# A change to a kernel

A Trainium2 kernel in Tile for eight cores. Each change is traced through the code before it is run; then its result is given, and at the end why.

## The inputs

From the reference program:

~~~python
D_MODEL = 1024
BATCH = 1
SEQ = 1024
DEPTH = 1
MIX_WIDTH = D_MODEL
HG_WIDTH = MIX_WIDTH // 2
HG_HEAD_DIM = 128
HG_HEADS = HG_WIDTH // HG_HEAD_DIM
GL_WIDTH = MIX_WIDTH - HG_WIDTH
GL_HEADS = 4
GL_DV = GL_WIDTH // GL_HEADS
GL_DK = GL_DV // 2
GL_QK = GL_HEADS * GL_DK
GATE_RANK = 16
GATE_TAU = 16.0
CHUNK = 16
N_GROUPS = 8
EXPERTS_PER_GROUP = 8
N_EXPERTS = N_GROUPS * EXPERTS_PER_GROUP
TOP_K = 2
D_EXPERT = D_MODEL // 2
MOE_BLOCK = 128
DEEPNORM_ALPHA = (2.0 * DEPTH) ** 0.25
DEEPNORM_BETA = (8.0 * DEPTH) ** -0.25
LN_EPS = 1e-5
IN_SPLITS = (HG_WIDTH, HG_WIDTH, HG_WIDTH, HG_WIDTH, GL_QK, GL_QK, GL_WIDTH, GATE_RANK, GL_WIDTH)
IN_COLS = sum(IN_SPLITS)
kernel_name = 'hymba_hgrn2_gla_hmoe_deepnorm'
_drawn_inputs = setup_float32
def setup_float32(seed: int = 0) -> dict:
    key = jax.random.key(0)
    ks = jax.random.split(key, 20)
    L = DEPTH
    f32 = jnp.float32
    def nrm(k, shape, scale):
        return jax.random.normal(k, shape, f32) * scale
    col_scale = jnp.concatenate([jnp.full((n,), DEEPNORM_BETA if i in (2, 6) else 1.0, f32)
                                 for i, n in enumerate(IN_SPLITS)])
    return {
        'x': nrm(ks[0], (BATCH, SEQ, D_MODEL), 1.0),
        'w_in': nrm(ks[1], (L, D_MODEL, IN_COLS), D_MODEL ** -0.5) * col_scale,
        'w_a2': nrm(ks[2], (L, GATE_RANK, GL_QK), GATE_RANK ** -0.5),
        'b_a': nrm(ks[3], (L, GL_QK), 0.1),
        'lb_logits': nrm(ks[4], (L + 1, HG_WIDTH), 0.5),
        'norm_h': 1.0 + nrm(ks[5], (L, HG_WIDTH), 0.02),
        'norm_g': 1.0 + nrm(ks[6], (L, GL_WIDTH), 0.02),
        'w_out': nrm(ks[7], (L, MIX_WIDTH, D_MODEL), MIX_WIDTH ** -0.5 * DEEPNORM_BETA),
        'ln1_g': 1.0 + nrm(ks[8], (L, D_MODEL), 0.02),
        'ln1_b': nrm(ks[9], (L, D_MODEL), 0.02),
        'w_group_router': nrm(ks[10], (L, D_MODEL, N_GROUPS), D_MODEL ** -0.5),
        'w_expert_router': nrm(ks[11], (L, D_MODEL, N_EXPERTS), D_MODEL ** -0.5),
        'w_gate': nrm(ks[12], (L, N_EXPERTS, D_MODEL, D_EXPERT), D_MODEL ** -0.5 * DEEPNORM_BETA),
        'w_up': nrm(ks[13], (L, N_EXPERTS, D_MODEL, D_EXPERT), D_MODEL ** -0.5 * DEEPNORM_BETA),
        'w_down': nrm(ks[14], (L, N_EXPERTS, D_EXPERT, D_MODEL), D_EXPERT ** -0.5 * DEEPNORM_BETA),
        'ln2_g': 1.0 + nrm(ks[15], (L, D_MODEL), 0.02),
        'ln2_b': nrm(ks[16], (L, D_MODEL), 0.02),
    }
def setup_float32(seed=0):
    import zlib
    import numpy as np
    out = dict(_drawn_inputs(seed))
    spreads = {}
    factors = {'w_a2': 2.684,
     'b_a': 6.441,
     'norm_h': 8.0,
     'norm_g': 8.0,
     'ln1_g': 2.947,
     'ln1_b': 2.803,
     'ln2_g': 2.863,
     'ln2_b': 2.858}
    for name, (base, spread) in spreads.items():
        noise = np.random.default_rng([zlib.crc32(name.encode()), seed]).standard_normal(out[name].shape)
        drawn = base * np.exp(spread * noise) if base else spread * noise
        out[name] = __import__('jax').numpy.asarray(drawn.astype(out[name].dtype))
    for name, factor in factors.items():
        out[name] = (out[name] * factor).astype(out[name].dtype)
    return out
def setup_inputs():
    return {k: jnp.asarray(v).astype(jnp.bfloat16) for k, v in setup_float32(0).items()}
~~~

## The kernel

This version passes the check below. Parts that the changes do not touch are left out, as marked.

~~~python
import numpy as np
import concourse.bass as bass
from concourse import mybir
from concourse.replica_groups import get_dma_mask_from_physical, logical_to_physical_core_id
from concourse.libnrt import PhysicalAddress
AXES = ("core_a", "core_b", "hbm")
NC = 8
T, D = 1024, 1024
CE = 64
NB = 2
CAP = 16 * NB
ALPHA = 2.0 ** 0.25
EPS = 1e-5
NMETA = 16
ROW = D + NMETA
BF = mybir.dt.bfloat16
# ... lines 17 to 22 left out
AX = mybir.AxisListType
GROUPS = [list(range(NC))]
# ... lines 25 to 30 left out
def _const_table():
    cols = {}
    parts = []
    def add(name, a):
# ... lines 35 to 41 left out
    add("io8", np.tile(np.arange(8), (128, 1)))
    add("io32m", np.tile(np.arange(CAP) - 256, (128, 1)))
    add("ioCm", np.tile(np.arange(CE) - 256, (128, 1)))
    add("gsub", np.tile(np.repeat(np.arange(8), 8), (128, 1)))
    return np.concatenate(parts, 1).astype(np.float32), cols
def _core_table():
    t = np.zeros((NC, 128, 8), np.float32)
    for c in range(NC):
        hg = c < 4
        t[c, :, 0] = 1.0 if hg else 0.0
        if hg:
            t[c, :, 2] = 128 ** -0.5
        else:
            t[c, :64, 1] = 1.0
            t[c, :64, 2] = 64 ** -0.5
# ... lines 57 to 62 stand in the diff
    ctab, cc = _const_table()
    consts = nc.inline_tensor(ctab.astype(mybir.dt.np(BF)), name="consts_bf")
    cores = nc.inline_tensor(_core_table(), name="core_scalars")
    sp = nc.sync
    V, A, G, PE = nc.vector, nc.scalar, nc.gpsimd, nc.tensor
    x2 = ins["x"][0]
    w_in = ins["w_in"][0]
    from contextlib import ExitStack
    with ExitStack() as es:
        kp = es.enter_context(tc.sbuf_pool(name="keep", bufs=1))
        wp = es.enter_context(tc.sbuf_pool(name="wts", bufs=1))
# ... lines 74 to 78 left out
        def core_col(i):
            return core[:, i:i + 1]
        xa = wp.tile([128, 8, 1024], BF, name="xa", tag="xa")
        w4 = wp.tile([128, 8, 512], BF, name="w4", tag="w4")
        wga = kp.tile([128, 8, 16], BF, name="wga")
        xr = x2.rearrange("(b p) d -> p b d", p=128)
        sp.dma_start(out=ct[:], in_=consts[:, :])
        sp.dma_start(out=xa[:, 0:2, :], in_=xr[:, 0:2, :])
        pid = nc.sync.partition_id()
# ... lines 88 to 96 left out
        sp.dma_start(out=w4[:, :, 128:256], in_=wr(off_f, 128))
        sp.dma_start(out=xa[:, 2:4, :], in_=xr[:, 2:4, :])
        sp.dma_start(out=wga[:], in_=w_in[:, 3072:3088].rearrange("(k p) c -> p k c", p=128))
        pid_sp = off(pid * 1, 0, 7)
        sp.dma_start(out=core[:], in_=cores[bass.ds(pid_sp, 1), :, :].rearrange("o p c -> (o p) c"))
        sp.dma_start(out=w4[:, :, 0:128], in_=wr(off_q, 128))
        sp.dma_start(out=xa[:, 4:6, :], in_=xr[:, 4:6, :])
# ... lines 104 to 107 left out
        sp.dma_start(out=a2r[64:80, :], in_=ins["w_a2"][0, :, bass.ds(off_a, 64)])
        bar = kp.tile([128, 1], BF, name="bar")
        V.memset(bar[:], 0.0)
        sp.dma_start(out=bar[0:64, :], in_=ins["b_a"][0, bass.ds(off_a, 64)].rearrange("(p o) -> p o", o=1))
        lbr = kp.tile([128, 2], BF, name="lbr")
        sp.dma_start(out=lbr[:], in_=ins["lb_logits"][:, bass.ds(off_h, 128)].rearrange("l p -> p l"))
        sp.dma_start(out=xa[:, 6:8, :], in_=xr[:, 6:8, :])
        off_v = off(1024 + h4 * 128 + g * 1536, 0, 3088)
        off_g = off(1536 + h4 * 128 + g * 1552, 0, 3472)
        sp.dma_start(out=w4[:, :, 256:384], in_=wr(off_v, 128))
        sp.dma_start(out=w4[:, :, 384:512], in_=wr(off_g, 128))
        gnr = kp.tile([128, 2], BF, name="gnr")
        sp.dma_start(out=gnr[:, 0:1], in_=ins["norm_h"][0, bass.ds(off_h, 128)].rearrange("(p o) -> p o", o=1))
        sp.dma_start(out=gnr[:, 1:2], in_=ins["norm_g"][0, bass.ds(off_h, 128)].rearrange("(p o) -> p o", o=1))
        off_t = off(pid * 128, 0, 896)
        wrg = kp.tile([128, 8, 8], BF, name="wrg")
        wre = kp.tile([128, 8, 64], BF, name="wre")
# ... lines 125 to 131 stand in the diff
            i = sp.dma_start(out=out, in_=in_)
            if len(chain) >= 4:
                tc.add_manual_dep(i.ins, chain[-4].ins.name,
# ... lines 135 to 143 stand in the diff
                    wdma(wgu[:, j, k:k + 2], ins[n][0, e].rearrange("(p k) f -> p k f", p=128)[:, k:k + 2])
            for k in range(4):
                wdma(wd[:, k], ins["w_down"][0, e, k * 128:(k + 1) * 128, :])
            wts.append((wgu, wd))
        load_expert(0)
        sp.dma_start(out=xm[:], in_=x2[bass.ds(off_t, 128), :])
        sp.dma_start(out=wrg[:], in_=ins["w_group_router"][0].rearrange("(p k) c -> p k c", p=128))
        sp.dma_start(out=wre[:], in_=ins["w_expert_router"][0].rearrange("(p k) c -> p k c", p=128))
        for i, n in enumerate(("ln1_g", "ln1_b")):
            sp.dma_start(out=lnp[:, i, :], in_=ins[n][0, :].rearrange("(p k) -> p k", p=128))
        for i, n in enumerate(("ln1_g", "ln1_b", "ln2_g", "ln2_b")):
            sp.dma_start(out=lnr[i:i + 1, :], in_=ins[n][:, :])
        onesb = kp.tile([128, 128], BF, name="onesb")
# ... lines 157 to 163 stand in the diff
        onesf = kp.tile([128, 128], F32, name="onesf")
        G.memset(onesf[:], 1.0 / D)
        identb, trib = C("ident"), C("tri")
        identf = kp.tile([128, 128], F32, name="identf")
        G.tensor_copy(identf[:], identb)
        warm = kp.tile([128, 1], F32, name="warm")
        A.preload_act_table_set("natural_log_exp_and_others")
        caus = kp.tile([128, 128], U8, name="caus")
        G.tensor_copy(caus[:], C("causal"))
        glam = kp.tile([128, 8, 16], U8, name="glam")
        V.tensor_copy(glam[:], core_col(4).unsqueeze(2).to_broadcast([128, 8, 16]))
        a2 = kp.tile([128, 128], BF, name="a2")
        V.memset(a2[:], 0.0)
# ... lines 177 to 183 stand in the diff
        V.tensor_scalar(lbd[:, 1:2], lbd[:, 1:2], 1.0, None, ALU.add)
# ... lines 185 to 192 stand in the diff
        xT = wp.tile([128, 8, 1024], BF, name="xT", tag="xT")
        with tc.sbuf_pool(name="mix", bufs=1) as mp, tc.psum_pool(name="psA", bufs=1) as pA:
            def H4(name, tag=None, bufs=1, shape=(128, 512), dt=F32):
                return mp.tile(list(shape), dt, name=name, tag=tag or name, bufs=bufs)
            def H2(name, tag=None, bufs=1, shape=(128, 4, 128)):
                return mp.tile(list(shape), BF, name=name, tag=tag or name, bufs=bufs)
            bm = H2("bm")
# ... lines 200 to 207 stand in the diff
                p = pj(name)
                for k in range(8):
                    PE.matmul(p[:], lhsT=w4[:, k, lo:lo + 128], rhs=xT[:, k, ts], start=(k == 0), stop=(k == 7))
                return p
            st = [dict() for _ in range(2)]
            def transposes(h):
                for b in range(4 * h, 4 * h + 4):
                    pt = pA.tile([128, 8, 128], BF, name="pt", tag="pt", bufs=2)
# ... lines 216 to 218 left out
            def qk(h):
# ... lines 220 to 231 left out
                A.activation(s["kpv"][:], p1[:], ACT.Identity, scale=core_col(1), bias=Bhg)
                z = H4("z", bufs=2)
                V.scalar_tensor_tensor(z[:], p1[:], core_col(0), p2s[:], ALU.mult, ALU.add)
                s["z"] = z
            def qproj(h):
                s = st[h]
                pq = proj(0, slice(h * 512, h * 512 + 512), "pq")
                s["q"] = H4("q", bufs=2)
                A.activation(s["q"][:], pq[:], ACT.Identity, scale=core_col(2))
# ... lines 241 to 266 stand in the diff
                    b = 4 * h + n
                    for k in range(8):
                        PE.matmul(pv[:, n, :], lhsT=xT[:, k, b * 128:(b + 1) * 128], rhs=w4[:, k, 256:384], start=(k == 0), stop=(k == 7))
# ... lines 270 to 275 stand in the diff
                ge = H4("ge")
                A.activation(ge[:], gc[:], ACT.Exp, scale=-1.0)
                A.activation(ge[:], ge[:], ACT.Ln, bias=1.0)
# ... lines 279 to 356 stand in the diff
                pss = pA.tile([128, 512], F32, name="pss", tag="pm", bufs=3)
                PE.matmul(pss[:], lhsT=onesb[:], rhs=sq[:], start=True, stop=True)
                og = H4("og")
                V.tensor_tensor(og[:], pof, s["gT"][:], ALU.mult)
                rr = H4("rr")
                A.activation(rr[:], pss[:], ACT.Ln, scale=1.0 / 128, bias=eps[:])
                A.activation(rr[:], rr[:], ACT.Exp, scale=-0.5)
                V.scalar_tensor_tensor(oT[:, 4 * h:4 * h + 4, :].rearrange("p n c -> p (n c)"), og[:], gain[:, 1:2], rr[:], ALU.mult, ALU.mult)
            transposes(0)
            qk(0)
            transposes(1)
# ... lines 368 to 375 stand in the diff
            wrb = mp.tile([128, 8, 72], F32, name="wrb")
            lnpf = kp.tile([128, 2, 8], F32, name="lnpf")
            G.tensor_copy(lnpf[:], lnp[:])
            G.tensor_tensor(wrf[:, :, 0:8], wrg[:], lnpf[:, 0, :].unsqueeze(2).to_broadcast([128, 8, 8]), ALU.mult)
# ... lines 380 to 391 stand in the diff
                A.copy(wcm[:], pcs[:, 0, :])
                G.tensor_tensor(wrf[:], wrf[:], wcm[:].unsqueeze(1).to_broadcast([128, 8, 72]), ALU.subtract)
                idh = kp.tile([128, 2, 128], BF, name="idh")
                a_hi = 1.1875
# ... lines 396 to 408 stand in the diff
        sp.dma_start(out=wout[:], in_=ins["w_out"][0].rearrange("(k p) d -> p k d", p=128))
        load_expert(3)
        rp = es.enter_context(tc.sbuf_pool(name="post", bufs=1))
        load_expert(4, rp)
        def table_after(name, inst):
            p = A.preload_act_table_set(name)
# ... lines 415 to 421 stand in the diff
            inc = co.remote_dma_broadcast_einops(orx[:], oT[:], remote_sem=co.sems[0], rearrange="R P S F -> S P R F")
            co.wait_inc(co.sems[0], inc, acquire=[orx[:]])
        T_ = lambda name, shape, dt=F32, **k: rp.tile(list(shape), dt, name=name, **k)
        def ln_stats(src, pfx):
            sx = T_(pfx + "st", (128, 2, 6))
            for i in range(2):
                V.bn_stats(sx[:, i, :], src(i))
            mv = T_(pfx + "mv", (128, 2))
            V.bn_aggr(mv[:], sx[:].rearrange("p a b -> p (a b)"))
            rs = T_(pfx + "rs", (128, 1))
            A.activation(rs[:], mv[:, 1:2], ACT.Ln, bias=eps[:])
            A.activation(rs[:], rs[:], ACT.Exp, scale=-0.5)
            return mv, rs
        zz = T_("zz", (128, 1024))
        xh = T_("xh", (128, ROW), BF)
        PT = T_("PT", (128, NB, 128), BF)
        xs = T_("xs", (128, NB, ROW), BF)
        xg = T_("xg", (128, NB, ROW), BF)
# ... lines 440 to 446 stand in the diff
            for hf in range(2):
                for k in range(8):
                    PE.matmul(ph[hf][:], lhsT=orx[:, k, :], rhs=wout[:, k, hf * 512:hf * 512 + 512], start=False, stop=(k == 7))
                A.copy(zz[:, hf * 512:hf * 512 + 512], ph[hf][:])
            mv, rs = ln_stats(lambda i: ph[i][:], "l1")
# ... lines 452 to 458 stand in the diff
                    V.tensor_copy(x1T[:, 0:4, :], px[:])
                else:
                    A.copy(x1T[:, 4:8, :], px[:])
            pr = pD.tile([128, 72], F32, name="pr", tag="pr")
            for k in range(8):
                PE.matmul(pr[:], lhsT=x1T[:, k, :], rhs=wrf[:, k, :], start=(k == 0), stop=(k == 7))
# ... lines 465 to 470 stand in the diff
            g8 = T_("g8", (128, 8))
            gi8 = T_("gi8", (128, 8), U32)
            V.max_with_indices(g8[:], gi8[:], lg[:, 0:8])
            gi = T_("gi", (128, 1))
            V.tensor_copy(gi[:], gi8[:, 0:1])
            oh8 = T_("oh8", (128, 8), BF)
            V.tensor_scalar(oh8[:], C("io8"), gi[:], None, ALU.is_equal)
            pp = pD.tile([128, 8], F32, name="pp", tag="pr")
            PE.matmul(pp[:], lhsT=trib, rhs=oh8[:], start=True, stop=True)
# ... lines 480 to 483 left out
            pm = T_("pm", (128, 8))
# ... lines 485 to 491 left out
            ng = T_("ng", (128, 1))
            G.tensor_scalar(ng[:], g8[:, 0:1], -1.0, None, ALU.mult)
            ge = T_("gexp", (128, 8))
            sg = T_("sg", (128, 1))
# ... lines 496 to 508 left out
            V.tensor_tensor(xh[:, 1024:1032], M1[:], M2[:], ALU.add)
            wf = T_("wf", (128, 2))
            V.tensor_scalar(dv[:, 0:1], dv[:, 1:2], 1.0, sg[:], ALU.add, ALU.mult)
            V.reciprocal(wf[:, 0:1], dv[:, 0:1])
            V.tensor_tensor(wf[:, 1:2], wf[:, 0:1], dv[:, 1:2], ALU.mult)
            V.tensor_scalar(M1[:], M1[:], wf[:, 0:1], None, ALU.mult)
            V.scalar_tensor_tensor(xh[:, 1032:1040], M2[:], wf[:, 1:2], M1[:], ALU.mult, ALU.add)
            for b in range(NB):
                lt = P[:, b, :, :].rearrange("p s i -> p (s i)")
# ... lines 518 to 525 stand in the diff
                PE.matmul(pmt[:], lhsT=lt, rhs=xh[:, 1024:ROW], start=True, stop=True)
                V.tensor_copy(xs[:, b, 1024:ROW], pmt[:])
            for b in range(NB):
                ptp = pD.tile([128, 128], BF, name="ptp", tag="ptp")
# ... lines 530 to 558 stand in the diff
                    PE.matmul(pps[:, b, :], lhsT=onesb[:], rhs=xg[:, b2, 1024:1032], start=False, stop=(b2 == b - 1))
            pmb = T_("pmb", (128, NB, 8))
            V.scalar_tensor_tensor(pmb[:], xg[:, :, 1024:1032], -256.0, pps[:], ALU.mult, ALU.add)
            for eh in range(2):
                for b in range(NB):
                    V.tensor_tensor(Pe[:, b, 4 * eh:4 * eh + 4], C("ioCm").unsqueeze(1).to_broadcast([128, 4, CE]),
                                    pmb[:, b, 4 * eh:4 * eh + 4].unsqueeze(2).to_broadcast([128, 4, CE]), ALU.is_equal)
# ... lines 566 to 572 stand in the diff
                    if k % 2 == 0:
                        V.tensor_scalar(xeT[:, k, cs], pxe[:], lnpf[:, 0, k:k + 1], lnpf[:, 1, k:k + 1], ALU.mult, ALU.add)
                    else:
# ... lines 576 to 585 stand in the diff
                pgu = pG.tile([128, 2, 4, CE], F32, name="pgu", tag="pgu", bufs=2)
                for j in range(2):
                    for fm in range(4):
                        for k in range(8):
                            PE.matmul(pgu[:, j, fm, :], lhsT=wgu[:, j, k, fm * 128:(fm + 1) * 128], rhs=xeT[:, k, es_],
                                      start=(k == 0), stop=(k == 7))
                sl = op.tile([128, 4, CE], F32, name="sl")
                i = A.activation(sl[:], pgu[:, 0], ACT.Silu)
                if e == 7:
                    table_after("natural_log_exp_and_others", i)
                hT = op.tile([128, 4, CE], BF, name="hT", bufs=3)
# ... lines 597 to 603 stand in the diff
                    order = [(fm, e) for fm in range(4) for e in range(2)] if p < 3 else [(fm, e) for e in range(2) for fm in range(4)]
# ... lines 605 to 611 stand in the diff
                    for b in range(NB):
                        PE.matmul(pcmb[b][hf][:], lhsT=Q[:, p, b, :], rhs=y[:, hf * 512:hf * 512 + 512],
                                  start=(p == 0), stop=(p == 3))
            up(0)
            for b in range(NB):
                pq2 = pG.tile([128, 4, 128], BF, name="pq2", tag="py", bufs=2)
                for pr_ in range(4):
                    PE.transpose(pq2[:, pr_, :], Pw[:, b, 2 * pr_:2 * pr_ + 2, :].rearrange("p e c -> p (e c)"), identb)
                A.copy(Q[:, :, b, :], pq2[:])
            load_expert(6)
            up(1)
            for p in range(4):
                if p < 3:
                    up(2 * p + 2)
# ... lines 626 to 638 stand in the diff
        yrx = T_("yrx", (128, NB, 1024), BF, tag="xs")
        with tc.collective(replica_groups=GROUPS, shared_outs=[yrx[:]], sems=1) as co:
            inc = co.remote_dma_broadcast_einops(yrx[:], ysend[:], remote_sem=co.sems[0], rearrange="R (S a) b c -> S (R a) b c")
            co.wait_inc(co.sems[0], inc, acquire=[yrx[:]])
        z2 = T_("z2", (128, 1024), tag="zz")
        ofin = T_("ofin", (128, 1024), BF, tag="Pe")
        with tc.psum_pool(name="psH", bufs=1) as pH:
            keep_warm(pH, "kw", identb, ysend[:, NB - 1, 512:1024], 7)
            for hf in range(2):
                c5 = slice(hf * 512, hf * 512 + 512)
                pz = pH.tile([128, 512], F32, name=f"pz{hf}")
                for b in range(NB):
                    PE.matmul(pz[:], lhsT=PT[:, b, :], rhs=yrx[:, b, c5], start=(b == 0), stop=(b == NB - 1))
                V.tensor_tensor(z2[:, c5], x1a[:, c5], pz[:], ALU.add)
            mv2, rs2 = ln_stats(lambda i: z2[:, i * 512:i * 512 + 512], "l2")
# ... lines 654 to 668 stand in the diff
~~~

## The check

Each version is built for the chip and then run in the instruction-level simulator with its race detector on. The run must end, and the outputs must be finite and agree with the reference within bounds. A version can fail by a data race, a semaphore race, a deadlock, NaN or inf, wrong values, a read of memory that it has not written, or a refusal by the build. The simulator fills memory that was never written with NaN and refuses most reads of bytes that still belong to an earlier tile. Tile gives a tile its slot at its first write; tiles of one tag take their slots in the order in which the code first writes them, while other ready work may be reordered; a deadlock over slots is found when the kernel is built. The race detector takes semaphore waits and drains, with what follows from them, as order. Queue order serves between TensorE's matmuls and transposes, except in the row-tile case below; on another engine it does not order a compute instruction's write after an earlier compute instruction's read, whatever the distance. It also counts as data races, when nothing orders them, two engines on one PSUM bank and 32-partition quadrant, reads included; two matmuls from different row tiles of one tiling mode into one bank and quadrant; and two Pool instructions in which different Q7 cores both read or both write the same 16 partitions, the cores being counted from each operand's start partition. A wait on an engine's compute instruction covers its earlier compute instructions. Most reads of SBUF or PSUM bytes last written under another tensor's name are refused, padding included.

## Change 1, to the kernel above

~~~diff
--- before.py
+++ after.py
@@ -57,6 +57,7 @@
         t[c, :, 3] = 1.0 if hg else 1.0 / 16.0
         t[c, :, 4] = 0.0 if hg else 1.0
         t[c, :, 5] = -t[c, :, 3]
+        t[c, :, 6] = -t[c, :, 4]
     return t
 def kernel(tc, ins, outs):
     nc = tc.nc
@@ -125,7 +126,7 @@
         xm = kp.tile([128, 1024], BF, name="xm")
         lnp = kp.tile([128, 2, 8], BF, name="lnp")
         lnr = kp.tile([4, 1024], BF, name="lnr")
-        SLOT = [("A0", "B0"), ("A1", "B1"), ("A2", "B2"), ("xa", "w4"), ("A3", "B3"), ("xT", "B0"), ("A0", "B1"), ("A1", "B2")]
+        SLOT = [("A0", "B0"), ("A1", "B1"), ("A2", "B2"), ("xa", "w4"), ("A3", "B3"), ("xT", "B5"), ("A0", "B0"), ("A1", "B1")]
         wts = []
         chain = []
         def wdma(out, in_):
@@ -135,9 +136,9 @@
                                   mybir.DependencyInfo(mybir.DependencyClass.Sync, mybir.DependencyReason.DATA),
                                   reason="weight stream depth")
             chain.append(i)
-        def load_expert(e, pool=None):
+        def load_expert(e, pool=None, poolA=None):
             ta, tb = SLOT[e]
-            wgu = (pool or wp).tile([128, 2, 8, 512], BF, name=f"wgu{e}", tag=ta)
+            wgu = (poolA or pool or wp).tile([128, 2, 8, 512], BF, name=f"wgu{e}", tag=ta)
             wd = (pool or wp).tile([128, 4, 1024], BF, name=f"wd{e}", tag=tb)
             for j, n in enumerate(("w_gate", "w_up")):
                 for k in range(0, 8, 2):
@@ -157,7 +158,7 @@
         V.memset(onesb[:], 1.0)
         rsel = kp.tile([4, 4, 128], BF, name="rsel")
         V.tensor_copy(rsel[:], C("ident")[0:4, 0:4].unsqueeze(2).to_broadcast([4, 4, 128]))
-        zer = kp.tile([128, 512], BF, name="zer")
+        zer = kp.tile([128, 128], BF, name="zer")
         V.memset(zer[:], 0.0)
         eps = kp.tile([128, 1], F32, name="eps")
         V.memset(eps[:], EPS)
@@ -177,7 +178,7 @@
         V.tensor_scalar(a2[:, 0:64], a2r[:], core_col(4), None, ALU.mult)
         bcol = kp.tile([128, 1], F32, name="bcol")
         V.tensor_scalar(bcol[:], bar[:], core_col(4), None, ALU.mult)
-        lbd = kp.tile([128, 6], F32, name="lbd")
+        lbd = kp.tile([128, 8], F32, name="lbd")
         V.tensor_tensor(lbd[:, 0:1], lbr[:, 1:2], lbr[:, 0:1], ALU.subtract)
         V.tensor_scalar(lbd[:, 0:1], lbd[:, 0:1], 80.0, None, ALU.min)
         A.activation(lbd[:, 1:2], lbd[:, 0:1], ACT.Exp)
@@ -185,8 +186,9 @@
         V.reciprocal(lbd[:, 1:2], lbd[:, 1:2])
         V.tensor_tensor(lbd[:, 2:3], lbd[:, 1:2], core_col(0), ALU.mult)
         V.tensor_tensor(lbd[:, 3:4], core_col(0), lbd[:, 2:3], ALU.subtract)
-        V.tensor_scalar(lbd[:, 4:5], lbd[:, 3:4], -1.0, None, ALU.mult)
-        Ahg, Bhg, nBhg = lbd[:, 2:3], lbd[:, 3:4], lbd[:, 4:5]
+        V.tensor_scalar(lbd[:, 4:5], lbd[:, 3:4], 1e-18, None, ALU.max)
+        A.activation(lbd[:, 5:6], lbd[:, 4:5], ACT.Ln)
+        Ahg, Bhg, lnB = lbd[:, 2:3], lbd[:, 3:4], lbd[:, 5:6]
         gain = kp.tile([128, 2], F32, name="gain")
         oT = kp.tile([128, 8, 128], BF, name="oT")
         orx = kp.tile([128, 8, 128], BF, name="orx")
@@ -200,8 +202,8 @@
             G.memset(bm[:], 1.0)
             G.memset(bm[:, :, 0:1], 0.0)
             wup = pA.tile([128, 512], F32, name="wup", tag="pm", bufs=3)
-            for i in range(6):
-                PE.matmul(wup[:], lhsT=zer[:, 0:128], rhs=zer[:], start=True, stop=True)
+            for i in range(22):
+                PE.matmul(wup[:, 0:128], lhsT=zer[:], rhs=onesb[:], start=True, stop=True)
             def pj(name):
                 return pA.tile([128, 512], F32, name=name, tag="pj", bufs=3)
             def proj(lo, ts, name):
@@ -241,26 +243,25 @@
             def gates(h):
                 s = st[h]
                 z = s["z"]
-                zc = H4("zc")
-                V.tensor_scalar(zc[:], z[:], 40.0, 0.0, ALU.add, ALU.min)
-                V.tensor_scalar(z[:], z[:], -40.0, None, ALU.max)
+                zm = H4("zm")
+                V.tensor_scalar(zm[:], z[:], -40.0, None, ALU.max)
                 ee = H4("ee")
-                A.activation(ee[:], z[:], ACT.Exp, scale=-1.0)
+                A.activation(ee[:], zm[:], ACT.Exp, scale=-1.0)
                 l2 = H4("l2")
                 A.activation(l2[:], ee[:], ACT.Ln, bias=1.0)
                 l1 = H4("l1")
                 A.activation(l1[:], ee[:], ACT.Ln, bias=1.0, scale=Ahg)
+                sg = H4("sg")
+                A.activation(sg[:], l2[:], ACT.Exp, scale=-1.0, bias=lnB)
+                V.scalar_tensor_tensor(l2[:], z[:], core_col(6), l2[:], ALU.mult, ALU.max)
                 V.tensor_tensor(l1[:], l1[:], l2[:], ALU.subtract)
-                V.scalar_tensor_tensor(l1[:], zc[:], core_col(4), l1[:], ALU.mult, ALU.add)
-                sg = H4("sg")
-                A.activation(sg[:], l2[:], ACT.Exp, scale=-1.0)
                 kk = s["kpv"]
-                V.scalar_tensor_tensor(kk[:], sg[:], nBhg, s["kpv"][:], ALU.mult, ALU.add)
+                (G if h == 0 else V).tensor_tensor(kk[:], kk[:], sg[:], ALU.subtract)
                 s["kk"] = kk
                 bb = H4("bb", bufs=2, shape=(128, 4, 128))
                 V.tensor_tensor_scan(bb[:].rearrange("p n c -> p (n c)"), bm[:].rearrange("p n c -> p (n c)"), l1[:], 0.0, ALU.mult, ALU.add)
                 s["bb"] = bb
-            def vg(h):
+            def vproj(h):
                 s = st[h]
                 pv = pA.tile([128, 4, 128], F32, name="pv", tag="pj", bufs=3)
                 for n in range(4):
@@ -270,6 +271,8 @@
                 v = H2("v", bufs=2)
                 A.copy(v[:], pv[:])
                 s["v"] = v
+            def gproj(h):
+                s = st[h]
                 pg = proj(384, slice(h * 512, h * 512 + 512), "pg")
                 gc = H4("gc", bufs=2)
                 V.tensor_scalar(gc[:], pg[:], -40.0, None, ALU.max)
@@ -279,78 +282,113 @@
                 A.activation(ge[:], ge[:], ACT.Exp, scale=-1.0)
                 G.tensor_tensor(gc[:], gc[:], ge[:], ALU.mult)
                 s["gT"] = gc
-            def scores(h):
+            def prep(h):
                 s = st[h]
                 bb = s["bb"]
                 b4 = bb[:].rearrange("p n (i c) -> p n i c", c=16)
                 mid = b4[:, :, :, 7]
+                bE = bb[:].rearrange("p n (i c) -> p n i c", c=32)[:, :, :, 31]
                 t0 = H4("t0", shape=(128, 4, 8, 16))
                 V.tensor_tensor(t0[:], b4, mid.unsqueeze(3).to_broadcast([128, 4, 8, 16]), ALU.subtract)
+                t0f = t0[:].rearrange("p n i c -> p (n i c)")
+                tb = H4("tb", shape=(128, 4, 32), bufs=2)
+                mp_ = mid.rearrange("p n (g e) -> p n g e", e=2)
+                G.tensor_tensor(tb[:, :, 0:4], mp_[:, :, :, 1], mp_[:, :, :, 0], ALU.subtract)
+                G.tensor_tensor(tb[:, :, 4:12].rearrange("p n (g e) -> p n g e", e=2), bE.unsqueeze(3).to_broadcast([128, 4, 4, 2]), mp_, ALU.subtract)
+                G.tensor_copy(tb[:, :, 12:14], mid[:, :, 0:2])
+                G.tensor_tensor(tb[:, :, 14:20].rearrange("p n (g e) -> p n g e", e=2), mp_[:, :, 1:4], bE[:, :, 0:3].unsqueeze(3).to_broadcast([128, 4, 3, 2]), ALU.subtract)
+                G.tensor_tensor(tb[:, :, 29:30], bE[:, :, 1:2], bE[:, :, 0:1], ALU.subtract)
+                G.tensor_tensor(tb[:, :, 30:32], bE[:, :, 2:3].to_broadcast([128, 4, 2]), bE[:, :, 0:2], ALU.subtract)
+                G.tensor_tensor(tb[:, :, 20:24], bE[:, :, 3:4].to_broadcast([128, 4, 4]), bE, ALU.subtract)
+                G.memset(tb[:, :, 24:25], 0.0)
+                G.tensor_copy(tb[:, :, 25:29], bE)
                 ek = H4("ek")
-                A.activation(ek[:], t0[:].rearrange("p n i c -> p (n i c)"), ACT.Exp, scale=core_col(5))
+                A.activation(ek[:], t0f, ACT.Exp, scale=core_col(5))
+                A.activation(tb[:], tb[:], ACT.Exp, scale=core_col(3))
                 eq = H4("eq")
-                A.activation(eq[:], t0[:].rearrange("p n i c -> p (n i c)"), ACT.Exp, scale=core_col(3))
-                tb = H4("tb", shape=(128, 4, 10, 8))
-                V.tensor_tensor(tb[:, :, 0:8, :], mid.unsqueeze(3).to_broadcast([128, 4, 8, 8]),
-                                mid.unsqueeze(2).to_broadcast([128, 4, 8, 8]), ALU.subtract)
-                V.tensor_copy(tb[:, :, 8, :], mid)
-                V.tensor_tensor(tb[:, :, 9, :], bb[:, :, 127:128].to_broadcast([128, 4, 8]), mid, ALU.subtract)
-                V.tensor_scalar(tb[:], tb[:], 0.0, None, ALU.min)
-                A.activation(tb[:], tb[:], ACT.Exp, scale=core_col(3))
-                gb = H4("gb", shape=(128, 4), bufs=2)
-                A.activation(gb[:], bb[:, :, 127], ACT.Exp, scale=core_col(3))
-                s["gb"] = gb
-                kt = H4("kt", shape=(128, 4, 8, 16))
-                V.tensor_tensor(kt[:].rearrange("p n i c -> p (n i c)"), ek[:], s["kk"][:], ALU.mult)
+                A.activation(eq[:], t0f, ACT.Exp, scale=core_col(3))
+                s["tb"] = tb
+                eo = lambda t: t.rearrange("p (n g e c) -> p n g e c", n=4, g=4, e=2)
+                ng = lambda t: t.rearrange("p n g c -> p (n g) c")
+                kte = H2("kte", bufs=2, shape=(128, 4, 4, 16))
+                kw = H2("kw", bufs=2, shape=(128, 4, 4, 2, 16))
+                kg = H2("kg", bufs=2, shape=(128, 4, 4, 2, 16))
+                bc = lambda t, n: t.unsqueeze(3).to_broadcast([128, 4, t.shape[2], n])
+                V.tensor_tensor(kte[:], eo(ek[:])[:, :, :, 0], eo(s["kk"][:])[:, :, :, 0], ALU.mult)
+                V.tensor_tensor(kw[:, :, :, 1], eo(ek[:])[:, :, :, 1], eo(s["kk"][:])[:, :, :, 1], ALU.mult)
                 qh = H2("qh", bufs=2)
-                V.tensor_tensor(qh[:].rearrange("p n c -> p (n c)"), eq[:], s["q"][:], ALU.mult)
-                ke = H2("ke", bufs=1)
-                G.tensor_tensor(ke[:].rearrange("p n (i c) -> p n i c", c=16), kt[:], tb[:, :, 9, :].unsqueeze(3).to_broadcast([128, 4, 8, 16]), ALU.mult)
+                (G if h == 0 else V).tensor_tensor(qh[:].rearrange("p n c -> p (n c)"), eq[:], s["q"][:], ALU.mult)
+                tk = tb[:, :, 4:12].rearrange("p n (g e) -> p n g e", e=2)
+                V.tensor_tensor(kw[:, :, :, 0], kte[:], bc(tb[:, :, 0:4], 16), ALU.mult)
+                V.tensor_tensor(kg[:, :, :, 0], kte[:], bc(tk[:, :, :, 0], 16), ALU.mult)
+                V.tensor_tensor(kg[:, :, :, 1], kw[:, :, :, 1], bc(tk[:, :, :, 1], 16), ALU.mult)
+                kgf = kg[:].rearrange("p n g e c -> p n g (e c)")
+                kx = H2("kx", bufs=2, shape=(128, 4, 3, 32))
+                V.tensor_tensor(kx[:, :, 1:3], kgf[:, :, 0:2], bc(tb[:, :, 30:32], 32), ALU.mult)
+                V.tensor_tensor(kx[:, :, 0:1], kgf[:, :, 0:1], bc(tb[:, :, 29:30], 32), ALU.mult)
+                qg = H2("qg", bufs=2)
+                G.tensor_tensor(qg[:].rearrange("p n (i c) -> p n i c", c=16), qh[:].rearrange("p n (i c) -> p n i c", c=16), bc(tb[:, :, 12:20], 16), ALU.mult)
+                ke = H2("ke", bufs=2)
+                G.tensor_tensor(ke[:].rearrange("p n (i c) -> p n i c", c=32), kgf, bc(tb[:, :, 20:24], 32), ALU.mult)
                 qe = H2("qe", bufs=2)
-                G.tensor_tensor(qe[:].rearrange("p n (i c) -> p n i c", c=16), qh[:].rearrange("p n (i c) -> p n i c", c=16),
-                                tb[:, :, 8, :].unsqueeze(3).to_broadcast([128, 4, 8, 16]), ALU.mult)
-                s["qe"] = qe
+                G.tensor_tensor(qe[:].rearrange("p n (i c) -> p n i c", c=32), qg[:].rearrange("p n (i c) -> p n i c", c=32), bc(tb[:, :, 24:28], 32), ALU.mult)
+                s.update(qe=qe, ke=ke, qg=qg, qh=qh, kte=kte, kw=kw, kgf=kgf, kx=kx)
+            def scores(h):
+                s = st[h]
                 scT = H2("scT", bufs=2)
                 G.memset(scT[:], 0.0)
                 psc = pA.tile([128, 4, 128], F32, name="psc", tag="pm", bufs=3)
-                PE.matmul(psc[:].rearrange("p a b -> p (a b)"), lhsT=zer[:, 0:128], rhs=zer[:], start=True, stop=False, skip_group_check=True)
-                for i in range(8):
-                    w = 16 * (i + 1)
-                    kh = H2("kh", bufs=3, shape=(128, 4, i + 1, 16))
-                    V.tensor_tensor(kh[:], kt[:, :, 0:i + 1, :], tb[:, :, i, 0:i + 1].unsqueeze(3).to_broadcast([128, 4, i + 1, 16]), ALU.mult)
-                    for n in range(4):
-                        PE.matmul(psc[0:w, n, 16 * i:16 * i + 16], lhsT=kh[:, n].rearrange("p i c -> p (i c)"),
-                                  rhs=qh[:, n, 16 * i:16 * i + 16], start=False, stop=(i == 7), skip_group_check=True)
+                PE.matmul(psc[:].rearrange("p a b -> p (a b)"), lhsT=zer[:], rhs=bm[:].rearrange("p n c -> p (n c)"), start=True, stop=False, skip_group_check=True)
+                cf = lambda t: t.rearrange("p e c -> p (e c)")
+                def mm(r0, n, c0, lhsT, rhs):
+                    PE.matmul(psc[r0:r0 + lhsT.shape[1], n, c0:c0 + rhs.shape[1]], lhsT=lhsT, rhs=rhs, start=False, stop=True, skip_group_check=True)
+                qh, qg, kgf, kx = s["qh"], s["qg"], s["kgf"], s["kx"]
+                for n in range(4):
+                    for i in range(4):
+                        mm(32 * i, n, 32 * i, s["kte"][:, n, i], qh[:, n, 32 * i:32 * i + 16])
+                        mm(32 * i, n, 32 * i + 16, cf(s["kw"][:, n, i]), qh[:, n, 32 * i + 16:32 * i + 32])
+                for n in range(4):
+                    mm(0, n, 32, kgf[:, n, 0], qg[:, n, 32:64])
+                    mm(32, n, 64, kgf[:, n, 1], qg[:, n, 64:96])
+                    mm(64, n, 96, kgf[:, n, 2], qg[:, n, 96:128])
+                    mm(0, n, 64, kx[:, n, 0], qg[:, n, 64:96])
+                    mm(0, n, 96, cf(kx[:, n, 1:3]), qg[:, n, 96:128])
                 V.copy_predicated(scT[:], caus[:].unsqueeze(1).to_broadcast([128, 4, 128]), psc[:])
                 s["scT"] = scT
+            def state(h):
+                s = st[h]
                 pk = pA.tile([128, 4, 128], BF, name="pk", tag="pt", bufs=2)
                 for n in range(4):
-                    PE.transpose(pk[:, n, :], ke[:, n, :], identb)
+                    PE.transpose(pk[:, n, :], s["ke"][:, n, :], identb)
                 kT = H2("kT")
                 A.copy(kT[:], pk[:])
                 pu = pA.tile([128, 4, 128], F32, name="pu", tag="pm", bufs=3)
                 for n in range(4):
                     PE.matmul(pu[:, n, :], lhsT=kT[:, n, :], rhs=s["v"][:, n, :], start=True, stop=True)
                 s["pu"] = pu
+                s["S"] = []
+                for n in range(4):
+                    if h == 1 and n == 3:
+                        break
+                    Sn = mp.tile([128, 128], F32, name="S", tag="S", bufs=3)
+                    if h == 0 and n == 0:
+                        V.tensor_copy(Sn[:], pu[:, n, :])
+                    else:
+                        V.scalar_tensor_tensor(Sn[:], Sst[0][:], s["tb"][:, n, 28:29], pu[:, n, :], ALU.mult, ALU.add)
+                    Sb = mp.tile([128, 128], BF, name="Sb", tag="Sb", bufs=8)
+                    A.copy(Sb[:], Sn[:])
+                    Sst[0] = Sn
+                    Sbs.append(Sb)
+            Sbs = [None]
             Sst = [None, None]
             def output(h):
                 s = st[h]
                 po = pA.tile([128, 4, 128], F32, name="po", tag="pj", bufs=3)
                 for n in range(4):
-                    first = h == 0 and n == 0
-                    PE.matmul(po[:, n, :], lhsT=s["v"][:, n, :], rhs=s["scT"][:, n, :], start=True, stop=first)
-                    if not first:
-                        PE.matmul(po[:, n, :], lhsT=Sst[1][:], rhs=s["qe"][:, n, :], start=False, stop=True)
-                    if h == 1 and n == 3:
-                        break
-                    Sn = mp.tile([128, 128], F32, name="S", tag="S", bufs=2)
-                    if first:
-                        V.tensor_copy(Sn[:], s["pu"][:, n, :])
-                    else:
-                        V.scalar_tensor_tensor(Sn[:], Sst[0][:], s["gb"][:, n:n + 1], s["pu"][:, n, :], ALU.mult, ALU.add)
-                    Sb = mp.tile([128, 128], BF, name="Sb", tag="Sb", bufs=8)
-                    A.copy(Sb[:], Sn[:])
-                    Sst[0], Sst[1] = Sn, Sb
+                    Sb = Sbs[4 * h + n]
+                    PE.matmul(po[:, n, :], lhsT=s["v"][:, n, :], rhs=s["scT"][:, n, :], start=True, stop=Sb is None)
+                    if Sb is not None:
+                        PE.matmul(po[:, n, :], lhsT=Sb[:], rhs=s["qe"][:, n, :], start=False, stop=True)
                 sq = H2("sq", shape=(128, 512))
                 pof = po[:].rearrange("p n c -> p (n c)")
                 A.activation(sq[:], pof, ACT.Square)
@@ -368,8 +406,10 @@
             gates(0)
             qk(1)
             qproj(0)
+            prep(0)
             gates(1)
             qproj(1)
+            vproj(0)
             V.tensor_scalar(gain[:, 0:1], gnr[:, 1:2], core_col(4), None, ALU.mult)
             V.scalar_tensor_tensor(gain[:, 1:2], gnr[:, 0:1], core_col(0), gain[:, 0:1], ALU.mult, ALU.add)
             wrf = kp.tile([128, 8, 72], F32, name="wrf")
@@ -380,12 +420,11 @@
             G.tensor_tensor(wrf[:, :, 8:72], wre[:], lnpf[:, 0, :].unsqueeze(2).to_broadcast([128, 8, 64]), ALU.mult)
             G.tensor_tensor(wrb[:, :, 0:8], wrg[:], lnpf[:, 1, :].unsqueeze(2).to_broadcast([128, 8, 8]), ALU.mult)
             G.tensor_tensor(wrb[:, :, 8:72], wre[:], lnpf[:, 1, :].unsqueeze(2).to_broadcast([128, 8, 64]), ALU.mult)
-            wsum = mp.tile([128, 2, 72], F32, name="wsum")
             def router_prep():
+                pcs = pA.tile([128, 2, 72], F32, name="pcs", tag="pm", bufs=3)
                 for j, w in enumerate((wrf, wrb)):
-                    V.tensor_reduce(wsum[:, j, :], w[:].rearrange("p k c -> p c k"), AX.X, ALU.add)
-                pcs = pA.tile([128, 2, 72], F32, name="pcs", tag="pm", bufs=3)
-                PE.matmul(pcs[:].rearrange("p a b -> p (a b)"), lhsT=onesf[:], rhs=wsum[:].rearrange("p a b -> p (a b)"), start=True, stop=True)
+                    for k in range(8):
+                        PE.matmul(pcs[:, j, :], lhsT=onesf[:], rhs=w[:, k, :], start=(k == 0), stop=(k == 7))
                 lcst = kp.tile([128, 72], F32, name="lcst")
                 A.activation(lcst[:], pcs[:, 1, :], ACT.Copy, scale=float(D))
                 wcm = kp.tile([128, 72], F32, name="wcm")
@@ -396,13 +435,17 @@
                 G.tensor_scalar(idh[:, 0, :], C("ident"), a_hi, None, ALU.mult)
                 G.tensor_scalar(idh[:, 1, :], C("ident"), ALPHA - a_hi, None, ALU.mult)
                 return lcst, idh
-            vg(0)
             scores(0)
-            vg(1)
-            lcst, idh = router_prep()
+            state(0)
+            gproj(0)
+            vproj(1)
+            prep(1)
             output(0)
             scores(1)
+            state(1)
+            gproj(1)
             output(1)
+            lcst, idh = router_prep()
         wout = wp.tile([128, 8, 1024], BF, name="wout", tag="xT")
         load_expert(1)
         load_expert(2)
@@ -415,7 +458,7 @@
             tc.add_manual_dep(p.ins, inst.ins.name, mybir.DependencyInfo(mybir.DependencyClass.Sync, mybir.DependencyReason.DATA),
                               reason="table set order")
         def keep_warm(pool, tag, lhsT, rhs, n):
-            f = pool.tile([128, 512], F32, name="kw", tag=tag)
+            f = pool.tile([128, 512], F32, name="kw", tag=tag, bufs=2 if tag == "pgu" else 1)
             for _ in range(n):
                 PE.matmul(f[:], lhsT=lhsT, rhs=rhs, start=True, stop=True)
         with tc.collective(replica_groups=GROUPS, shared_outs=[orx[:]], sems=1) as co:
@@ -440,7 +483,17 @@
         P = T_("P", (128, NB, 8, 16), BF)
         with tc.psum_pool(name="psD", bufs=1) as pD:
             ph = [pD.tile([128, 512], F32, name=f"ph{hf}") for hf in range(2)]
-            keep_warm(pD, "kw", identb, oT[:, 4:8, :].rearrange("p n c -> p (n c)"), 4)
+            lnb = T_("lnb", (128, 3, 1024), BF)
+            x1a = T_("x1a", (128, 1024))
+            for i in range(4):
+                for hf in range(2):
+                    c5 = slice(hf * 512, hf * 512 + 512)
+                    pl = pD.tile([128, 512], F32, name="pl", tag=f"px{hf}")
+                    PE.matmul(pl[:], lhsT=rsel[:, i, :], rhs=lnr[:, c5], start=True, stop=True)
+                    if i == 1:
+                        A.activation(x1a[:, c5], pl[:], ACT.Copy, scale=ALPHA)
+                    else:
+                        (A.copy if i else V.tensor_copy)(lnb[:, (0, 0, 1, 2)[i], c5], pl[:])
             for hf in range(2):
                 for j in range(2):
                     PE.matmul(ph[hf][:], lhsT=idh[:, j, :], rhs=xm[:, hf * 512:hf * 512 + 512], start=(j == 0), stop=False)
@@ -452,7 +505,7 @@
             x1T = T_("x1T", (128, 8, 128))
             zk = zz[:].rearrange("p (d k) -> p k d", k=8)
             for hf in range(2):
-                px = pD.tile([128, 4, 128], F32, name=f"px{hf}")
+                px = pD.tile([128, 4, 128], F32, name=f"px{hf}", tag=f"px{hf}")
                 for k in range(4):
                     PE.transpose(px[:, k, :], zk[:, hf * 4 + k, :], identf[:])
                 if hf == 0:
@@ -465,6 +518,7 @@
             nmr = T_("nmr", (128, 1))
             V.scalar_tensor_tensor(nmr[:], mv[:, 0:1], -1.0, rs[:], ALU.mult, ALU.mult)
             V.tensor_scalar(xh[:, 512:1024], zz[:, 512:1024], rs[:], nmr[:], ALU.mult, ALU.add)
+            keep_warm(pD, "kw", identb, xh[:, 512:1024], 5)
             A.activation(xh[:, 0:512], zz[:, 0:512], ACT.Identity, scale=rs[:], bias=nmr[:])
             lg = T_("lg", (128, 72))
             V.scalar_tensor_tensor(lg[:], pr[:], rs[:], lcst[:], ALU.mult, ALU.add)
@@ -518,8 +572,8 @@
                 for hf in range(2):
                     px2 = pD.tile([128, 512], F32, name="px2", tag=f"ph{hf}")
                     PE.matmul(px2[:], lhsT=lt, rhs=xh[:, hf * 512:hf * 512 + 512], start=True, stop=True)
-                    if hf == 0:
-                        A.copy(xs[:, b, 0:512], px2[:])
+                    if hf == 0 or b == 0:
+                        A.copy(xs[:, b, hf * 512:hf * 512 + 512], px2[:])
                     else:
                         V.tensor_copy(xs[:, b, 512:1024], px2[:])
                 pmt = pD.tile([128, NMETA], F32, name="pmt", tag="pmt")
@@ -530,29 +584,20 @@
                 PE.transpose(ptp[:], P[:, b, :, :].rearrange("p s i -> p (s i)"), identb)
                 last = A.copy(PT[:, b, :], ptp[:])
         table_after("silu_and_others", last)
-        load_expert(5)
+        load_expert(5, rp, wp)
         with tc.collective(replica_groups=GROUPS, shared_outs=[xg[:]], sems=1) as co:
             inc = co.remote_dma_broadcast_einops(xg[:], xs[:], remote_sem=co.sems[0], rearrange="R (S a) b c -> S (R a) b c")
             co.wait_inc(co.sems[0], inc, acquire=[xg[:]])
         Pe = T_("Pe", (128, NB, 8, CE), BF)
-        Pw = T_("Pw", (128, NB, 8, CE), BF)
+        Pw = Pe
         NS = 8 * CE
         xeT = T_("xeT", (128, 8, NS), BF)
         Q = T_("Q", (128, 4, NB, 128), BF)
         xgk = xg[:, :, 0:1024].rearrange("p b (d k) -> p b k d", k=8)
-        with tc.psum_pool(name="psF", bufs=1) as pF:
-            lnb = T_("lnb", (128, 3, 1024), BF)
-            x1a = T_("x1a", (128, 1024))
-            for i in range(4):
-                for hf in range(2):
-                    c5 = slice(hf * 512, hf * 512 + 512)
-                    pl = pF.tile([128, 512], F32, name="pl", tag="pxe", bufs=6)
-                    PE.matmul(pl[:], lhsT=rsel[:, i, :], rhs=lnr[:, c5], start=True, stop=True)
-                    if i == 1:
-                        A.activation(x1a[:, c5], pl[:], ACT.Copy, scale=ALPHA)
-                    else:
-                        (A.copy if i else V.tensor_copy)(lnb[:, (0, 0, 1, 2)[i], c5], pl[:])
-            pps = pF.tile([128, NB, 8], F32, name="pps")
+        ysend = T_("ysend", (128, NB, 1024), BF, tag="x1T")
+        with tc.psum_pool(name="psG", bufs=1) as pG, tc.sbuf_pool(name="mo", bufs=2) as op:
+            keep_warm(pG, "pgu", identb, xs[:, NB - 1, 512:1024], 6)
+            pps = pG.tile([128, NB, 8], F32, name="pps", tag="py", bufs=2)
             for b in range(NB):
                 PE.matmul(pps[:, b, :], lhsT=trib, rhs=xg[:, b, 1024:1032], start=True, stop=(b == 0))
                 for b2 in range(b):
@@ -566,7 +611,7 @@
             for eh in range(2):
                 cs = slice(eh * NS // 2, (eh + 1) * NS // 2)
                 for k in range(8):
-                    pxe = pF.tile([128, NS // 2], F32, name="pxe", tag="pxe", bufs=6)
+                    pxe = pG.tile([128, NS // 2], F32, name="pxe", tag=f"c{k % 4}")
                     for b in range(NB):
                         PE.matmul(pxe[:], lhsT=xgk[:, b, k, :], rhs=Pe[:, b, 4 * eh:4 * eh + 4].rearrange("p e c -> p (e c)"),
                                   start=(b == 0), stop=(b == NB - 1))
@@ -576,10 +621,10 @@
                         A.activation(xeT[:, k, cs], pxe[:], ACT.Identity, scale=lnpf[:, 0, k:k + 1], bias=lnpf[:, 1, k:k + 1])
             for b in range(NB):
                 G.tensor_tensor(Pw[:, b], Pe[:, b], xg[:, b, 1032:1040].unsqueeze(2).to_broadcast([128, 8, CE]), ALU.mult)
-        ysend = T_("ysend", (128, NB, 1024), BF, tag="x1T")
-        with tc.psum_pool(name="psG", bufs=1) as pG, tc.sbuf_pool(name="mo", bufs=2) as op:
-            pcmb = [[pG.tile([128, 512], F32, name=f"pc{b}{hf}") for hf in range(2)] for b in range(NB)]
+            pcmb = [[pG.tile([128, 512], F32, name=f"pc{b}{hf}", tag=f"c{2 * b + hf}") for hf in range(2)] for b in range(NB)]
             hTs = {}
+            ycopy = []
+            yy = T_("yy", (128, 2, 1024), BF, tag="xg")
             def up(e):
                 wgu = wts[e][0]
                 es_ = slice(e * CE, e * CE + CE)
@@ -597,7 +642,7 @@
                 V.tensor_tensor(hT[:], sl[:], pgu[:, 1], ALU.mult)
                 hTs[e] = hT
             def down(p):
-                y = op.tile([128, 1024], BF, name="y")
+                y = yy[:, p % 2]
                 for hf in range(2):
                     c5 = slice(hf * 512, hf * 512 + 512)
                     py = pG.tile([128, 512], F32, name="py", tag="py", bufs=2)
@@ -605,7 +650,7 @@
                     for fm, e in order:
                         PE.matmul(py[e * CE:e * CE + CE, :], lhsT=hTs[2 * p + e][:, fm, :], rhs=wts[2 * p + e][1][:, fm, c5],
                                   start=(fm == 0), stop=(fm == 3), skip_group_check=True)
-                    (V.tensor_copy if hf == 0 else A.copy)(y[:, c5], py[:])
+                    ycopy.append((V.tensor_copy if hf == 0 else A.copy)(y[:, c5], py[:]))
                 return y
             def combine(p, y):
                 for hf in range(2):
@@ -626,13 +671,15 @@
                 y = down(p)
                 if p == 0:
                     load_expert(7)
+                    ar = op.tile([128, 1], F32, name="ar", bufs=1)
+                    V.tensor_scalar(ar[:], rs[:], ALPHA, None, ALU.mult)
+                    i0 = V.scalar_tensor_tensor(zz[:], zz[:], mv[:, 0:1], lnb[:, 0, :], ALU.subtract, ALU.mult)
+                    V.scalar_tensor_tensor(x1a[:], zz[:], ar[:], x1a[:], ALU.mult, ALU.add)
+                    tc.add_manual_dep(i0.ins, ycopy[0].ins.name, mybir.DependencyInfo(mybir.DependencyClass.Sync, mybir.DependencyReason.DATA),
+                                      reason="residual in the slack of the expert phase")
                 if p < 3:
                     up(2 * p + 3)
                 combine(p, y)
-            ar = op.tile([128, 1], F32, name="ar", bufs=1)
-            V.tensor_scalar(ar[:], rs[:], ALPHA, None, ALU.mult)
-            V.scalar_tensor_tensor(zz[:], zz[:], mv[:, 0:1], lnb[:, 0, :], ALU.subtract, ALU.mult)
-            V.scalar_tensor_tensor(x1a[:], zz[:], ar[:], x1a[:], ALU.mult, ALU.add)
             for hf in range(2):
                 for b in range(NB):
                     (V.tensor_copy if b == 0 else A.copy)(ysend[:, b, hf * 512:hf * 512 + 512], pcmb[b][hf][:])
@@ -654,15 +701,20 @@
             V.scalar_tensor_tensor(z2[:], z2[:], mv2[:, 0:1], lnb[:, 1, :], ALU.subtract, ALU.mult)
             V.scalar_tensor_tensor(ofin[:], z2[:], rs2[:], lnb[:, 2, :], ALU.mult, ALU.add)
         oall = wp.tile([128, 8, 1024], BF, name="oall", tag="xa")
-        with tc.collective(replica_groups=GROUPS, shared_outs=[oall[:]], sems=1) as co:
-            for arm in tc.SwitchCoreId([mybir.EngineType.Pool, mybir.EngineType.SP]):
+        orow = outs[0][0].rearrange("(b p) d -> p b d", p=128)
+        with tc.collective(replica_groups=GROUPS, shared_outs=[oall[:]], sems=NC) as co:
+            for arm in tc.SwitchCoreId([mybir.EngineType.Pool, mybir.EngineType.SP, mybir.EngineType.Activation]):
                 r = arm.logical % NC
                 base = arm.logical - r
                 phys = [logical_to_physical_core_id(base + k, arm.node_id_4) for k in range(NC)]
                 masks = [get_dma_mask_from_physical(q_, phys[0]) for q_ in phys]
                 dst = PhysicalAddress.from_phys(phys[0])
-                co.remote_dma(oall[:, r, :], ofin[:], remote_sem=co.sems[0], pid=dst.pnc, routing_id=dst.rid, dma_engine_mask=masks[r])
-                if r == 0:
-                    co.wait_inc(co.sems[0], sum(bin(k).count("1") for k in masks), acquire=[oall[:]])
-                    for b in range(0, 8, 2):
-                        sp.dma_start(out=outs[0][0].rearrange("(b p) d -> p b d", p=128)[:, b:b + 2], in_=oall[:, b:b + 2, :])
+                if r:
+                    co.remote_dma(oall[:, r, :], ofin[:], remote_sem=co.sems[r], pid=dst.pnc, routing_id=dst.rid, dma_engine_mask=masks[r])
+                else:
+                    co.wait_entry_barrier(synchronizes=[oall[:]])
+                    sp.dma_start(out=orow[:, 0], in_=ofin[:])
+                    for k in (1, 2, 4, 5, 6, 3, 7):
+                        co.wait_inc(co.sems[k], bin(masks[k]).count("1"), acquire=[oall[:, k, :]])
+                    for j, k in enumerate((1, 2, 4, 5, 6, 3, 7)):
+                        (sp if j % 2 else A).dma_start(out=orow[:, k], in_=oall[:, k, :])
~~~

### Trace

1. The hunks, in order.
 - Core column 6 is `-t[c,:,4]`. `SLOT` moves wd5 to "B5", wd6 to "B0" and wd7 to "B1". `load_expert` gains `poolA`.
 - `zer` shrinks to 128 columns, `lbd` grows to 8, `lnB` is new, and warm-up runs 22 short matmuls into `wup[:,0:128]`.
 - `gates` drops `zc` and uses the bias `lnB`. `vg` is split into `vproj` and `gproj`.
 - `scores` is split into `prep`, `scores` and `state`, with `tb` [128,4,32], kte, kw, kg, kx and qg. `output` reads `Sbs`.
 - `router_prep` sums over k on TensorE and moves to the end of the mix phase.
 - `lnb` and `x1a` move into psD through tags px0 and px1. `keep_warm` moves.
 - psF merges into psG (pgu, py, c0..c3). `Pw = Pe`, and `yy` takes tag "xg". The residual moves to p == 0.
 - The final gather uses 8 semaphores, and core 0 stores its own rows directly.

2. Gates. Is the algebra kept? `sg = exp(-l2 + lnB)` equals B·sigmoid(z), and `kk - sg` replaces `kpv - B*sg`. On GLA cores B = 0 is floored at 1e-18, so `Ln` gives about -41 and sg is negligible. `l2 = max(z*col6, l2)` is max(-z, softplus) for GLA; for HG it is max(±0, l2) = l2, since l2 ≥ 0. With z = -60, the clamped l2 is 40 and the max gives 60, which matches the old `zc` correction of -20. `sg` is read from l2 before the in-place write, and Tile orders that write after the read.

3. `tb` coverage: 0:4, 4:12, 12:14, 14:20, 20:24, 24:25, 25:29, 29:30 and 30:32 cover all 32 columns before the Exp reads them. Every difference is later minus earlier of a non-increasing scan, so the removed `min` clamp loses nothing beyond rounding. Column 28 is bE[3], the chunk's total decay, which replaces `gb`.

4. Do the score blocks cover the causal triangle? For group i, kte with 16 query columns covers even-even, and kw with 32 keys covers odd queries. Off-diagonal: 0→1, 1→2 and 2→3 use kg; 0→2 uses kx[0], scaled by bE1-bE0; 0→3 and 1→3 use kx[1:3] on rows 0..63, scaled by bE2-bE0 and bE2-bE1. All six pairs are present. For a key in group 0 and a query in group 3, the exponents are (mid-b_k)+(bE0-mid)+(bE2-bE0)+(mid_q-bE2)+(b_q-mid_q) = b_q-b_k. This is right.

5. PSUM for psc. The opener has `start=True` on 128 rows × 512 columns with lhsT=zer and rhs=bm. bm is fully memset with finite values, so the result is zero and every bit is set. Later matmuls use `start=False` and add. Output starts are 0, 32, 64 and 96, with M of 16, 32 or 64. Could these race as tiles? Contraction is always 128 partitions, so there is one row tile. The Trainium skill (PSUM) says different column tiles may share a bank, while row tiles may not. No conflict arises.

6. Operand shapes. The 4-D views have three free dims at most, for example `bc(tk[:,:,:,0],16)` = [128,4,4,16] against kg[:,:,:,0] [128,4,4,16]; `kx[:,:,1:3]` is [128,4,2,32] on both sides. GpSimd reads only SBUF tiles (bb, tb, qh, qg, kgf, kk, sg). All operands start at partition 0, so the Q7 cores keep their own partitions.

7. State. h=0 appends four Sb, h=1 appends three, and `[None]` leads: 8 entries. `output(0)` reads 0..3 after `state(0)`. `output(1)` ends at entry 7, the state after chunk 6. Tag Sb has 8 slots and needs 7. S has 3 slots, where each Sn needs only its predecessor.

8. psA banks: pt 2 + pj 3 + pm 3 = 8. Each pj or pm tile is consumed by code that precedes any wait for a later one. The `pcs` groups run j=0 then j=1 in one bank. The second start clears bits, not data, and group 0 is complete, so both sums survive.

9. psD: ph0, ph1, px0, px1, pr, kw, pmt and ptp still make 8 banks on the printed tags. The `pl` tiles use px0 and px1, each copied out before px's first write. lnr, rsel and lnb have printed writers.

10. psG: pgu 2 + py 2 + c0..c3 = 8. pxe with k%4 is read each time; then pcmb takes the same tags, first written in `combine`. pps holds a py slot until pmb is formed, before pq2. No cycle appears.

11. Expert slots: does `load_expert(6)`, coded before `down(0)`, block on B0? wd6 waits for wd0's release, which follows `down(0)` on TensorE. `down(0)` needs wgu0, wgu1, hT, wd0 and wd1, all loaded earlier in the chain. Nothing that `down(0)` needs is queued behind wd6; the reload of 7 comes after it. No cycle.

12. `Pw = Pe`: the in-place GpSimd multiply follows the pxe matmuls, and Tile tracks that write after read. `yy` (4096 B) on xg's slot (4160 B): its first write waits for xg's readers, all coded earlier. Both 512-column halves and both 64-row halves are written before `combine` reads. `yy[:,0]` is rewritten at p=2, behind combine(0).

13. Moved residual. i0 depends on `ycopy[0]`, already issued in `down(0)`; it is the same direction as `table_after` uses. zz, mv, lnb and x1a are complete by then.

14. Space. Printed rp tiles sum: A3, B3, B5 = 32768; zz, xh, PT, xs, xg, P = 15520; lnb, x1a, x1T, Pe, xeT, Q = 26624; op 3616; small tiles about 928; total 79456. wts is 114688 and keep about 17680. placeholder Lines 480-508 and the consts table are partly left out, so the total cannot be closed. Net growth is 8192-2048-4096+32 in rp and op, less 768 in zer: 1312 B. The mix phase adds up to about 206 KB, below the limit. No overflow is shown, but this is a thin margin.

15. Final gather. Core r sends on `sems[r]`, and core 0 waits once per semaphore for the popcount of `masks[k]`, the count of which the old total was the sum. One sender per semaphore leaves no ambiguous increment. Each `acquire` covers exactly the slice stored later. Slice 0 is neither written nor read, because core 0 stores `ofin`. Activation is now listed in the switch, so `A.dma_start` is legal there. `wait_entry_barrier` keeps core 0 in the entry handshake without a send; its internals are not printed, and the Trainium skill does not say.

16. Weighing: no printed line yields a race, a stale read or wrong arithmetic. The riskiest new access is core 0's read of `oall[:, k, :]`, closed by `wait_inc(co.sems[k], ..., acquire=[oall[:, k, :]])`. What remains is the SBUF margin of step 14 and the entry barrier. The forecast is a pass.

Verdict before the run: it passes the check (chance of passing: 75 in 100).

### Result

The version passed the check.

## Why change 1 passed

A near version read memory that it had not written, or went out of bounds:

~~~text
concourse.bass_interp.WorkerFailure: Worker process crashed during simulation: 1 (exit code 1), 2 (exit code 1), 3 (exit code 1), 4 (exit code 1), 5 (exit code 1), 6 (exit code 1), 7 (exit code 1), 8 (exit code 1)
Worker 1 raised RuntimeError: Attempt to read data for sbuf tensor xh_878 (id: 130) accessed memory that's potentially conflicting with
- q_431 (line 198, id: 71)
(The other workers' errors are in this exception's `raised`, and on stderr.)
~~~

From that version to this one:

~~~diff
--- before.py
+++ after.py
@@ -516,8 +516,8 @@
             for k in range(8):
                 PE.matmul(pr[:], lhsT=x1T[:, k, :], rhs=wrf[:, k, :], start=(k == 0), stop=(k == 7))
-            keep_warm(pD, "kw", identb, xh[:, 512:1024], 5)
             nmr = T_("nmr", (128, 1))
             V.scalar_tensor_tensor(nmr[:], mv[:, 0:1], -1.0, rs[:], ALU.mult, ALU.mult)
             V.tensor_scalar(xh[:, 512:1024], zz[:, 512:1024], rs[:], nmr[:], ALU.mult, ALU.add)
+            keep_warm(pD, "kw", identb, xh[:, 512:1024], 5)
             A.activation(xh[:, 0:512], zz[:, 0:512], ACT.Identity, scale=rs[:], bias=nmr[:])
             lg = T_("lg", (128, 72))
~~~

The place where it could most easily have broken is the added warm-up `keep_warm(pD, "kw", identb, xh[:, 512:1024], 5)`. Its five matmuls read columns 512 to 1023 of `xh`, a post-phase tile. The line that keeps this right stands directly above it: `V.tensor_scalar(xh[:, 512:1024], zz[:, 512:1024], rs[:], nmr[:], ALU.mult, ALU.add)`. It writes exactly the 512 columns read, under the name `xh`, and Tile makes the later TensorE read wait for that write.

The near version differs only in having the `keep_warm` line above `nmr` and that write. Program order then gave the matmuls no earlier write to depend on. The message reports a read of `xh_878` whose memory conflicts with `q_431`, a mix-phase tile. It does not name the instruction, but the moved line is the only difference between the versions, and with it below the write the run passes, so the refused read is that line's.

The deciding rule is the check's: most reads of bytes last written under another tensor's name are refused. It comes from the check's text and the message, not from a skill page. The `kw` result has no printed reader, so the output would not show the fault. The other places that could break, the score blocks, PSUM tags, expert slots and gather, are closed by the lines the trace quotes or counts.

On a chip. No chip run of this version is shown, and a pass in the simulator leaves that open.

The trace in hindsight. The forecast was right, but no step decided the case that the near version shows: step 1 says only "`keep_warm` moves", although the diff removes one call that read `oT` and adds two that read `xh` and `xs`, and no later step asks who writes `xh[:, 512:1024]` before the matmuls read it. Steps 2 to 5 and 7 to 13 recount correctly. Step 6's list of the tiles that GpSimd reads is incomplete: at h == 0 `qh` is formed there from `eq` and `s["q"]`, which are SBUF tiles too, so its conclusion stands.

Step 14 is false at "8192-2048-4096+32" and "1312 B": `ar` had an `op` tile before the change too, so nothing printed adds 32; the growth is 2048 less 768, or 1280. Its mix-phase total is not itemised, and its keep figure rests partly on left-out lines.

Step 15 is false at "core 0 waits once per semaphore": `wait_inc` only declares the count, and each store of `oall[:, k, :]` waits. The pass settles its entry-barrier doubt and the space margin for this build.

To carry over. When a change adds or moves a matmul whose result nobody reads, such as a clock warm-up, check that the exact columns it reads were already written under that tile's name by an earlier line in program order.
